# A change to a kernel

A Trainium2 kernel in Tile. Each change is traced through the code before it is run; then its result is given, and at the end why.

## The reference

~~~python
import numpy as np
def setup_inputs():
    batch, seq_len, vocab = 8, 1024, 8192
    logits = np.random.randn(batch, seq_len, vocab).astype(np.float32)
    labels = np.random.randint(0, vocab, (batch, seq_len)).astype(np.int32)
    return {
        "logits": logits,
        "labels": labels,
    }
def reference(logits: np.ndarray, labels: np.ndarray) -> np.ndarray:
    logits_max = np.max(logits, axis=-1, keepdims=True)
    exp_logits = np.exp(logits - logits_max)
    softmax = exp_logits / np.sum(exp_logits, axis=-1, keepdims=True)
    batch, seq_len, vocab = logits.shape
    one_hot = np.zeros_like(logits)
    batch_idx = np.arange(batch)[:, None]
    seq_idx = np.arange(seq_len)[None, :]
    one_hot[batch_idx, seq_idx, labels] = 1.0
    return (softmax - one_hot).astype(np.float32)
import numpy as _np_drawn
_drawn = setup_inputs
def setup_inputs():
    _np_drawn.random.seed(115843249)
    return _drawn()
~~~

## The kernel

This version passes the check below.

~~~python
from contextlib import ExitStack
import concourse.bass as bass
import concourse.tile as tile
from concourse import mybir
from concourse._compat import with_exitstack
P = 128
G = 2
SLOTS = 3
R = SLOTS * G
WIDE = [0 < b < SLOTS for b in range(32)]
LAST = 4
@with_exitstack
def kernel_body(
    ctx: ExitStack,
    tc: tile.TileContext,
    logits: bass.AP,
    labels: bass.AP,
    out: bass.AP,
):
    nc = tc.nc
    fp32 = mybir.dt.float32
    i32 = mybir.dt.int32
    i16 = mybir.dt.int16
    Act = mybir.ActivationFunctionType
    Alu = mybir.AluOpType
    x_nv = logits.flatten_outer_dims()
    o_nv = out.flatten_outer_dims()
    N, V = x_nv.shape
    T = N // P
    B = T // G
    lab_bp = labels.rearrange("a b -> (a b)").rearrange("(b q) -> b q", q=G * P)
    x_b = x_nv.rearrange("(b p j) v -> b p j v", p=P, j=G)
    o_b = o_nv.rearrange("(b p j) v -> b p j v", p=P, j=G)
    const = ctx.enter_context(tc.tile_pool(name="const", bufs=1))
    psum = ctx.enter_context(tc.tile_pool(name="psum", bufs=1, space=bass.MemoryType.PSUM))
    X = const.tile([P, SLOTS, G, V], fp32)
    lab_raw = const.tile([B, G * P], labels.dtype)
    lab_f = const.tile([B, G, P], fp32)
    ident = const.tile([B, B], fp32)
    lab = const.tile([P, G, B], fp32)
    m, s, r = (const.tile([P, T], fp32, name=n) for n in ("m", "s", "r"))
    iota = psum.tile([P, V], i16)
    lab_ps = iota[:].bitcast(fp32)[:, :T].rearrange("p (j b) -> p j b", j=G)
    with tc.tile_critical():
        sem = tc.alloc_semaphore
        got = [[sem(f"got{i}{q}") for q in range(2)] for i in range(SLOTS)]
        put = [[sem(f"put{i}{q}") for q in range(2)] for i in range(SLOTS)]
        lab_got, dve, pe, pool = (sem(n) for n in ("lab_got", "dve", "pe", "pool"))
        count = {}
        def run(engine, waits, counter, method, **operands):
            for w in waits[:-1]:
                engine.wait_ge(*w)
            instruction = getattr(engine, method)(**operands)
            for w in waits[-1:]:
                instruction._wait_ge(*w)
            step = 16 if method == "dma_start" else 1
            instruction.then_inc(counter, step)
            count[counter.name] = count.get(counter.name, 0) + step
            return counter, count[counter.name]
        w_raw = run(nc.scalar, [], lab_got, "dma_start", out=lab_raw[:], in_=lab_bp)
        w = run(nc.gpsimd, [], pool, "memset", ap=ident[:], constant=0.0)
        w_ident = run(
            nc.gpsimd, [w], pool, "affine_select",
            out=ident[:], in_=ident[:], compare_op=Alu.not_equal, fill=1.0,
            base=0, pattern=[[-1, B]], channel_multiplier=1,
        )
        made = X[:, SLOTS - 1, G - 1, :].bitcast(i16)[:, :V]
        w_made = run(
            nc.gpsimd, [], pool, "iota", out=made, pattern=[[1, V]], base=0, channel_multiplier=0
        )
        step = mybir.dt.size(labels.dtype) // 4
        lab32 = lab_raw[:].bitcast(i32).rearrange("b (p j s) -> b j p s", j=G, s=step)
        w_lab = run(nc.vector, [w_raw], dve, "tensor_copy", out=lab_f[:], in_=lab32[:, :, :, 0])
        for j in range(G):
            w = run(
                nc.tensor, [w_ident, w_lab], pe, "transpose",
                out=lab_ps[:, j, :], in_=lab_f[:, j, :], identity=ident[:],
            )
        w_turned = run(nc.vector, [w], dve, "tensor_copy", out=lab[:], in_=lab_ps)
        w_iota = run(
            nc.vector, [w_turned, w_made], dve, "tensor_scalar",
            out=iota[:].bitcast(i32), in0=made.bitcast(i32), scalar1=0, scalar2=None, op0=Alu.bitwise_or,
        )
        def per_parity(name):
            return [sem(f"{name}{j}") for j in range(G)]
        max_of, exp_of, inv_of, scl_of, sub_of = map(per_parity, ("max", "exp", "inv", "scl", "sub"))
        def slot(k):
            return X[:, k // G, k % G, :]
        def column(a, k):
            return a[:, k : k + 1]
        def load(t):
            b, j = divmod(t, G)
            k = t % R
            after = [(put[k // G][q], t // R * 16) for q in range(G)] if t >= R else []
            if WIDE[b] and j == 0:
                after = after or [w_iota] * (b == SLOTS - 1)
                run(nc.sync, after, got[k // G][0], "dma_start", out=X[:, k // G], in_=x_b[b])
                nc.sync.sem_inc(got[k // G][1], 16)
            elif not WIDE[b]:
                run(
                    nc.sync, after[j : j + 1], got[k // G][j], "dma_start",
                    out=slot(k), in_=x_b[b, :, j, :],
                )
        def row_max(k, n):
            run(
                nc.vector, [(got[k // G][k % G], n)], max_of[k % G], "tensor_reduce",
                out=column(m, k), in_=slot(k), axis=mybir.AxisListType.X, op=Alu.max, negate=True,
            )
        def row_exp(k, n):
            run(
                nc.scalar, [(max_of[k % G], n)], exp_of[k % G], "activation", out=slot(k),
                in_=slot(k), func=Act.Exp, bias=column(m, k), scale=1.0, accum_out=column(s, k),
            )
        def invert(k, n):
            run(
                nc.vector, [(exp_of[k % G], n)], inv_of[k % G], "reciprocal",
                out=column(r, k), in_=column(s, k),
            )
        def row_scale(k, n, c=slice(0, V)):
            run(
                nc.scalar, [(inv_of[k % G], n)], scl_of[k % G], "activation", out=slot(k)[:, c],
                in_=slot(k)[:, c], func=Act.Copy, bias=0.0, scale=column(r, k),
            )
        def subtract(k, n, label, c=slice(0, V)):
            run(
                nc.vector, [(scl_of[k % G], n)], sub_of[k % G], "scalar_tensor_tensor",
                out=slot(k)[:, c], in0=iota[:, c], scalar=label, in1=slot(k)[:, c],
                op0=Alu.is_equal, op1=Alu.subtract, reverse1=True,
            )
        def store(k, n, target, c=slice(0, V)):
            run(
                nc.scalar, [(sub_of[k % G], n)], put[k // G][k % G], "dma_start",
                out=target[:, c], in_=slot(k)[:, c],
            )
        def counter(engine, first):
            reg = engine.alloc_register(f"from{first}")
            engine.reg_mov(reg, first)
            return reg
        ROUNDS = T // R
        for t in range(T):
            load(t)
        row_max(0, 16)
        row_exp(0, 1)
        done = [counter(nc.vector, q + 1) for q in range(SLOTS)]
        landed = counter(nc.vector, 16)
        with nc.vector.Fori(0, ROUNDS * SLOTS, SLOTS) as b:
            for k in range(R):
                invert(k, done[k // G])
                if k == R - 1:
                    nc.vector.reg_add(landed, landed, 16)
                row_max((k + 1) % R, landed)
                subtract(k, done[k // G], lab[:, k % G, bass.ds(b + k // G, 1)])
            for reg in done:
                nc.vector.reg_add(reg, reg, SLOTS)
        done = [counter(nc.scalar, q + 1) for q in range(SLOTS)]
        with nc.scalar.Fori(0, ROUNDS * SLOTS, SLOTS) as b:
            for k in range(R):
                row_scale(k, done[k // G])
                if k == R - 1:
                    for reg in done[: SLOTS - 1]:
                        nc.scalar.reg_add(reg, reg, SLOTS)
                row_exp((k + 1) % R, done[(k + 1) % R // G])
                target = o_b[bass.ds(b + k // G, 1), :, k % G, :]
                store(k, done[k // G], target.rearrange("o p v -> (o p) v"))
            nc.scalar.reg_add(done[-1], done[-1], SLOTS)
        for t in range(ROUNDS * R, T - 1):
            k, n = t % R, t // G + 1
            invert(k, n)
            row_max(k + 1, 16 * (ROUNDS + 1))
            row_scale(k, n)
            row_exp(k + 1, n + k % G)
            subtract(k, n, lab[:, t % G, t // G : t // G + 1])
            if t == T - 3:
                run(
                    nc.scalar, [(sub_of[1], n)], put[k // G][1], "dma_start",
                    out=o_b[t // G], in_=X[:, k // G],
                )
            elif t == T - 2:
                store(k, n, o_b[t // G, :, t % G, :])
        k, n = (T - 1) % R, B
        invert(k, n)
        for q in range(4):
            c = slice(q * V // 4, (q + 1) * V // 4)
            row_scale(k, n, c)
            subtract(k, n + q, lab[:, G - 1, B - 1 : B], c)
        half = V // 2
        store(k, n + 1, o_b[B - 1, :, G - 1, :], slice(0, half))
        store(k, n + 3, o_b[B - 1, :, G - 1, :], slice(half, V))
        stored = {}
        for t in range(T):
            stored[t % R] = stored.get(t % R, 0) + 16
        stored[k] += 16
        stored[k - G - 1] -= 16
        for q in sorted(range(R), key=lambda q: (q - k - 1) % R):
            nc.scalar.wait_ge(put[q // G][q % G], stored[q])
_INS = ['logits', 'labels']
_OUTS = [((8, 1024, 8192), 'float32')]
def kernel(**inputs):
    import numpy as _np
    import concourse.bacc as _bacc
    import concourse.tile as _tile
    from concourse import mybir as _mybir
    from concourse.bass_utils import run_bass_kernel_spmd as _run
    nc = _bacc.Bacc("TRN2", target_bir_lowering=False, num_devices=1)
    arrays, args = {}, []
    for name in _INS:
        a = _np.ascontiguousarray(inputs[name])
        if a.dtype.kind in "iu":
            a = a.astype(_np.int64)
        arrays[f"in_{name}_dram"] = a
        args.append(nc.dram_tensor(f"in_{name}_dram", a.shape, _mybir.dt.from_np(a.dtype), kind="ExternalInput").ap())
    for i, (shape, dtype) in enumerate(_OUTS):
        dt = _mybir.dt.from_np(_np.dtype(dtype))
        args.append(nc.dram_tensor(f"out_{i}_dram", shape, dt, kind="ExternalOutput").ap())
    with _tile.TileContext(nc) as tc:
        kernel_body(tc, *args)
    r = _run(nc, [arrays], core_ids=[0])
    got = tuple(r.results[0][f"out_{i}_dram"] for i in range(len(_OUTS)))
    return got[0]
~~~

## The check

Each version is built for the chip and then run in the instruction-level simulator with its race detector on. The run must end, and the outputs must be finite and agree with the reference within bounds. A version can fail by a data race, a semaphore race, a deadlock, NaN or inf, wrong values, a read of memory that it has not written, or a refusal by the build. The simulator fills memory that was never written with NaN and refuses most reads of bytes that still belong to an earlier tile. Tile gives a tile its slot at its first write; tiles of one tag take their slots in the order in which the code first writes them, while other ready work may be reordered; a deadlock over slots is found when the kernel is built.

## Change 1, to the kernel above

~~~diff
--- before.py
+++ after.py
@@ -7,7 +7,6 @@
 G = 2
 SLOTS = 3
 R = SLOTS * G
-WIDE = [0 < b < SLOTS for b in range(32)]
 LAST = 4
 @with_exitstack
 def kernel_body(
@@ -92,15 +91,8 @@
             b, j = divmod(t, G)
             k = t % R
             after = [(put[k // G][q], t // R * 16) for q in range(G)] if t >= R else []
-            if WIDE[b] and j == 0:
-                after = after or [w_iota] * (b == SLOTS - 1)
-                run(nc.sync, after, got[k // G][0], "dma_start", out=X[:, k // G], in_=x_b[b])
-                nc.sync.sem_inc(got[k // G][1], 16)
-            elif not WIDE[b]:
-                run(
-                    nc.sync, after[j : j + 1], got[k // G][j], "dma_start",
-                    out=slot(k), in_=x_b[b, :, j, :],
-                )
+            after = after[j : j + 1] or [w_iota] * (t == R - 1)
+            run(nc.sync, after, got[k // G][j], "dma_start", out=slot(k), in_=x_b[b, :, j, :])
         def row_max(k, n):
             run(
                 nc.vector, [(got[k // G][k % G], n)], max_of[k % G], "tensor_reduce",
@@ -170,13 +162,7 @@
             row_scale(k, n)
             row_exp(k + 1, n + k % G)
             subtract(k, n, lab[:, t % G, t // G : t // G + 1])
-            if t == T - 3:
-                run(
-                    nc.scalar, [(sub_of[1], n)], put[k // G][1], "dma_start",
-                    out=o_b[t // G], in_=X[:, k // G],
-                )
-            elif t == T - 2:
-                store(k, n, o_b[t // G, :, t % G, :])
+            store(k, n, o_b[t // G, :, t % G, :])
         k, n = (T - 1) % R, B
         invert(k, n)
         for q in range(4):
@@ -190,7 +176,6 @@
         for t in range(T):
             stored[t % R] = stored.get(t % R, 0) + 16
         stored[k] += 16
-        stored[k - G - 1] -= 16
         for q in sorted(range(R), key=lambda q: (q - k - 1) % R):
             nc.scalar.wait_ge(put[q // G][q % G], stored[q])
 _INS = ['logits', 'labels']
~~~

### Trace

1. The hunks, in order.
 - Hunk 1 deletes the module list `WIDE`.
 - Hunk 2 rewrites `load`. Batches 1 and 2 (t = 2..5, slots 2..5 of `X`) used one DMA per pair plus `sem_inc`. Every t now has its own DMA into `slot(k)` with `got[k // G][j]`. The wait on `w_iota` moves to t == R - 1.
 - Hunk 3 rewrites the tail. The paired store at t == T - 3 goes, and each of t = 60, 61, 62 calls `store`. This touches `put[0][0]`, `put[0][1]`, `put[1][0]`, `sub_of` and `o_b`.
 - Hunk 4 deletes `stored[k - G - 1] -= 16`, which sets the final wait on one `put` semaphore.

2. Constants. N = 8192, P = 128, so T = 64, B = 32, R = 6, `ROUNDS` = 10. The loops cover t = 0..59, the tail covers 60, 61 and 62, and the last row is t = 63 in slot 3.

3. Hunk 1: is `WIDE` still read anywhere? Its two uses were `if WIDE[b] and j == 0` and `elif not WIDE[b]`, both removed. `b` is still used in `x_b[b, :, j, :]`. No name is left dangling.

4. Hunk 2, the expression `after[j : j + 1] or [w_iota] * (t == R - 1)`. For t = 0..4, `after` is [] and the product is [], so there is no wait. For t = 5 it is `[w_iota]`. For t = 6, `after` is `[(put[0][0],16),(put[0][1],16)]` and j = 0 picks the first. For t = 33: k = 3, j = 1, giving `(put[1][1], 80)`. For t = 63: k = 3, giving `(put[1][1], 160)`. These steady values match the non-wide branch that was there.

5. Does an unguarded load overwrite the scratch iota? `made = X[:, SLOTS - 1, G - 1, :].bitcast(i16)[:, :V]` lies in `X[:, 2, 1]`, which is slot 5, its first 16 KiB. Slot 4 is `X[:, 2, 0]`, the 32 KiB before it, so the load of t = 4 shares no byte with `made` and needs no wait. The load of t = 5 overwrites it, and that one waits.

6. Is the wait of t = 5 strong enough? The counter `dve` goes 1 at `w_lab`, 2 at `w_turned`, 3 at `w_iota`. `w_iota` is the VectorE read of `made`, and it waits for `w_made`, the GpSimd write. Completion of count 3 thus covers both the write and the read. The increment is attached to the engine instruction itself, which the Trainium skill's PSUM page names as the form that fires on completion.

7. Could waiting there block the sync queue for ever? `w_iota` depends on `w_raw` on the scalar queue, on PE and on GpSimd, none of which waits on a sync load. VectorE has it ahead of `row_max(0, 16)`. The wait is met, and later loads follow.

8. The consumers of `got`. `row_max(k, n)` waits on `got[k // G][k % G]`. In round 0 `landed` is 16 for slots 1..5. Slots 2..5 now receive 16 each from their own DMA: `got[1][0]`, `got[1][1]`, `got[2][0]`, `got[2][1]`. Previously the odd one came from `sem_inc` at issue. At k = 5 `landed` becomes 32 before `row_max(0, landed)`, which load t = 6 supplies. In round 9, after the add at k = 5, it is 176 for slot 0, which load t = 60 supplies (11 loads). The tail waits 16 * 11 = 176 for slots 1, 2, 3, loaded at t = 61, 62, 63: 11 loads each. All agree.

9. Can two loads in flight mix on one `got` semaphore? The Trainium skill's DMA page warns that two DMAs sharing a semaphore can satisfy a wait early. Loads t and t + 6 share one. Load 8, for example, waits `put[1][0]` >= 16, the completed store of row 2, which follows `row_max` of row 2, which waited for load 2 in full. So load 2 has ended before load 8 is issued, and no increments mix.

10. Later rounds of those slots: does load 8 run over readers of slot 2? The store waits `sub_of[0]`, after `subtract`, after the scaling, exp and max. The chain `put` → load covers every earlier access of the slot. Slot 3 takes `put[1][1]` in the same way at load 9.

11. New DMA operands: `slot(k)` is [128, 8192] fp32 and `x_b[b, :, j, :]` is [128, 8192] with a contiguous last dim of 32 KiB. Partitions are dim 0 on the SBUF side. The dtype is fp32 on both sides, so nothing casts on the sync queue. No allocation grows.

12. Hunk 3, t = 60: k = 0, n = 31. `store(0, 31, o_b[30, :, 0, :])` waits `sub_of[0]` >= 31. Thirty even rows were subtracted in the loop (10 rounds × 3), and the tail's `subtract(0, 31, ...)` makes the count 31. The store therefore reads finished bytes. Its `put[0][0]` reaches 176.

13. t = 61: k = 1, n = 31, `sub_of[1]` is 31 after its subtract, target `o_b[30, :, 1, :]`, `put[0][1]` reaches 176. t = 62: k = 2, n = 32, `sub_of[0]` >= 32, target `o_b[31, :, 0, :]`, `put[1][0]` reaches 176. Row 60 is written once and row 61 once, so no DRAM row is missing or doubled. The last row's two half stores take `o_b[31, :, 1, :]`.

14. Does the newly added store at t = 60 create a cycle on the scalar queue? The scalar order is `row_scale(0)`, `row_exp(1)`, store(0), `row_scale(1)`. The vector order is `invert(0)`, `row_max(1)`, `subtract(0)`, `invert(1)`. `subtract(0)` needs only `scl_of[0]` = 31, already issued, and `row_exp(1)` needs the max issued before the subtract. The store's wait is met before `row_scale(1)` needs `inv_of[1]`. Nothing after writes slot 0: the last load to it is t = 60. It closes.

15. Does removing the paired store drop an ordering someone relied on? Its semaphore `put[0][1]` is waited on only by loads of slot 1 up to t = 61 (value 160) and by the final wait. Increment 11 comes after those in program dependence, as load 61 must land before row 61 is stored.

16. Hunk 4, final counts. Slots 0..3 hold 11 rows each, 176. Slots 4 and 5 hold 10 rows, 160. `stored[3] += 16` gives 192. Actual increments: slot 0 has 10 + 1 stores = 176, slot 1 is 176, slot 2 is 176, slot 3 has 10 + 2 half stores = 192, and slots 4 and 5 are 160. The deleted line lowered `stored[0]`, since k - G - 1 = 0, for the store that did not exist then. Now it exists and is waited for.

17. The two half stores share `put[1][1]`, but only the total 192 is waited for, so a mix cannot pass early. Load 63's wait at 160 completes before either exists, since they need row 63.

18. Weighing. Every count matches its producer, and no new access lacks an order. The riskiest new access is the unguarded load of slot 4 beside the load of slot 5, which overwrites `made`. It is closed by `[w_iota] * (t == R - 1)` together with the slot index of `made`. The forecast is a pass.

Verdict before the run: it passes the check (chance of passing: 96 in 100).

### Result

The version passed the check. It also gave the right result on a Trainium2 chip.

## Why change 1 passed

A near version failed with a data race:

~~~text
RaceCondition: Single-core race (core 0)
WRITE(X_61) without proper synchronization with prior op WRITE(X_61) which is Pool instruction #8, but this WRITE is only synchronized with Pool instructions through #4. The current op is SDMA packets on HWDGE queue of SP (qSPDynamicHW) engines 0,1,2,3,4,5,6,7,8,9,10,11,12,13,14,15 (#5 on engine 0).
Prior Instruction I-77 :  PL Iota out=[dt.int16@X_61_set+81920:[[98304, 128], [1, 8192]]] pattern=[[1, 8192]] base=0 channel_multiplier=0  update:S[pool]++1
[cut]
~~~

From that version to this one:

~~~diff
--- before.py
+++ after.py
@@ -8,5 +8,4 @@
 SLOTS = 3
 R = SLOTS * G
-WIDE = [False for b in range(32)]
 LAST = 4
 @with_exitstack
@@ -93,13 +92,6 @@
             k = t % R
             after = [(put[k // G][q], t // R * 16) for q in range(G)] if t >= R else []
-            if WIDE[b] and j == 0:
-                after = after or [w_iota] * (b == SLOTS - 1)
-                run(nc.sync, after, got[k // G][0], "dma_start", out=X[:, k // G], in_=x_b[b])
-                nc.sync.sem_inc(got[k // G][1], 16)
-            elif not WIDE[b]:
-                run(
-                    nc.sync, after[j : j + 1], got[k // G][j], "dma_start",
-                    out=slot(k), in_=x_b[b, :, j, :],
-                )
+            after = after[j : j + 1] or [w_iota] * (t == R - 1)
+            run(nc.sync, after, got[k // G][j], "dma_start", out=slot(k), in_=x_b[b, :, j, :])
         def row_max(k, n):
             run(
~~~

The weakest place is the start-up scratch. `made = X[:, SLOTS - 1, G - 1, :].bitcast(i16)[:, :V]` puts the Pool iota in slot 5, which the load of t = 5 overwrites. In the kernel before the change, `after = after or [w_iota] * (b == SLOTS - 1)` guarded the paired load. Now `after[j : j + 1] or [w_iota] * (t == R - 1)` guards the load of t = 5. `w_iota` is the third `dve` increment. It belongs to the VectorE read of `made`, which itself waits for `w_made`, so one wait covers both the Pool write and the read. The load of t = 4 fills slot 4 and shares no byte with `made`.

The near version had `WIDE` all False, so it always took the branch that passes only `after[j : j + 1]`. That list is empty for t < 6, so its load of slot 5 had no wait. The message names the prior write as the `Iota` at int16 offset 81920, which is byte 163840 = 5 × 32768, the start of slot 5. The later write is a DMA on the SP queue, likely the load of t = 5, though the text does not name its target slot.

The rule comes from the message: two writes of the same bytes, one by an engine and one by a DMA, need a synchronization between them.

In the tail, two single-row stores, at t = 60 and t = 61, replace the paired one, the store at t = 62 stays as it was, and `stored` counts 176 for slot 0 once more.

The trace in hindsight. The forecast was right. Steps 5 and 6 decided it, by placing `made` in slot 5 and reading `w_iota` as covering both the Pool write and the VectorE read.

The recount gives 176 for slots 0 to 2, 192 for slot 3 and 160 for slots 4 and 5. `landed` reaches 176 after round 9, `put[1][1]` is waited on at 160 by load 63, and `sub_of[0]` is 31 and then 32 in the tail.

The simulator pass agrees with the unguarded slot 4 load and the rewritten tail. The chip run separately gave the right result. No step rested on left-out lines.

To carry over. When a branch that carries a wait is merged away, find which slot holds borrowed scratch bytes. Check that the first load into that slot still waits for the last reader of the scratch.
